# A change to a kernel

A Trainium2 kernel in Tile for eight cores. Each change is traced through the code before it is run; then its result is given, and at the end why.

## The inputs

From the reference program:

~~~python
D_MODEL = 2048
BATCH = 1
SEQ = 256
DEPTH = 2
CHUNK = 64
EPS = 1e-6
A_BLOCK = 128
A_GROUPS = 4
A_WIDTH = D_MODEL // 2
A_GROUP_DIM = A_WIDTH // A_GROUPS
B_WINDOWS = (2, 4, 8, 16)
B_GROUPS = len(B_WINDOWS)
B_WIDTH = D_MODEL // 2
B_GROUP_DIM = B_WIDTH // B_GROUPS
EVEN_IN = 2 * A_WIDTH + B_WIDTH
EVEN_MIX = A_WIDTH + B_WIDTH
C_HEADS = 16
C_HEAD_DIM = 128
C_WIDTH = C_HEADS * C_HEAD_DIM
Q_BLOCK = 128
ODD_IN = 3 * C_WIDTH + C_HEADS
D_FF = 5632
CONV_WIDTH = 3
N_EVEN = (DEPTH + 1) // 2
N_ODD = DEPTH // 2
kernel_name = 'hybrid_gmlp_pool_fox_encoder'
_drawn_inputs = setup_float32
def setup_float32(seed: int = 0) -> dict:
    key = jax.random.key(0)
    ks = jax.random.split(key, 20)
    f32 = jnp.float32
    def nrm(k, shape, scale):
        return jax.random.normal(k, shape, f32) * scale
    return {
        'x': nrm(ks[0], (BATCH, SEQ, D_MODEL), 1.0),
        'norm_mix_g': 1.0 + nrm(ks[1], (DEPTH, D_MODEL), 0.05),
        'norm_ffn_g': 1.0 + nrm(ks[2], (DEPTH, D_MODEL), 0.05),
        'final_norm_g': 1.0 + nrm(ks[3], (D_MODEL,), 0.05),
        'w_in_even': nrm(ks[4], (N_EVEN, D_MODEL, EVEN_IN), D_MODEL ** -0.5),
        'ln_v_g': 1.0 + nrm(ks[5], (N_EVEN, A_GROUPS, A_GROUP_DIM), 0.05),
        'ln_v_b': nrm(ks[6], (N_EVEN, A_GROUPS, A_GROUP_DIM), 0.02),
        'w_spatial': nrm(ks[7], (N_EVEN, A_GROUPS, A_BLOCK, A_BLOCK), A_BLOCK ** -0.5),
        'b_spatial': 1.0 + nrm(ks[8], (N_EVEN, A_GROUPS, A_BLOCK), 0.1),
        'w_pool': nrm(ks[9], (N_EVEN, B_GROUPS, B_GROUP_DIM, B_GROUP_DIM), B_GROUP_DIM ** -0.5),
        'pool_scale': 1.0 + nrm(ks[10], (N_EVEN, B_WIDTH), 0.1),
        'w_out_even': nrm(ks[11], (N_EVEN, EVEN_MIX, D_MODEL), EVEN_MIX ** -0.5),
        'w_in_odd': nrm(ks[12], (N_ODD, D_MODEL, ODD_IN), D_MODEL ** -0.5),
        'b_forget': jax.random.uniform(ks[13], (N_ODD, C_HEADS), f32, 1.0, 5.0),
        'w_out_odd': nrm(ks[14], (N_ODD, C_WIDTH, D_MODEL), C_WIDTH ** -0.5),
        'w_up': nrm(ks[15], (DEPTH, D_MODEL, 2 * D_FF), D_MODEL ** -0.5),
        'conv_w': nrm(ks[16], (DEPTH, CONV_WIDTH, 2 * D_FF), CONV_WIDTH ** -0.5),
        'conv_b': nrm(ks[17], (DEPTH, 2 * D_FF), 0.02),
        'w_down': nrm(ks[18], (DEPTH, D_FF, D_MODEL), D_FF ** -0.5),
    }
def setup_float32(seed=0):
    import zlib
    import numpy as np
    out = dict(_drawn_inputs(seed))
    spreads = {}
    factors = {'ln_v_g': 3.074, 'ln_v_b': 7.312, 'conv_b': 3.409}
    for name, (base, spread) in spreads.items():
        noise = np.random.default_rng([zlib.crc32(name.encode()), seed]).standard_normal(out[name].shape)
        drawn = base * np.exp(spread * noise) if base else spread * noise
        out[name] = __import__('jax').numpy.asarray(drawn.astype(out[name].dtype))
    for name, factor in factors.items():
        out[name] = (out[name] * factor).astype(out[name].dtype)
    return out
def setup_inputs():
    return {k: jnp.asarray(v).astype(jnp.bfloat16) for k, v in setup_float32(0).items()}
~~~

## The kernel

This version passes the check below.

~~~python
import numpy as np
import ml_dtypes
from concourse import mybir
import concourse.bass as bass
bf = mybir.dt.bfloat16
f32 = mybir.dt.float32
AF = mybir.ActivationFunctionType
ALU = mybir.AluOpType
AX = mybir.AxisListType
ET = mybir.EngineType
GROUPS = [list(range(8))]
D, KB, T = 2048, 16, 128
FF, FC = 5632, 704
EPS = 1e-6
WINDOWS = (2, 4, 8, 16)
def input_shard_spec():
    ab = ("core_a", "core_b")
    al = ("core_a", "core_b", "hbm")
    return {
        "w_spatial": (None, ab, None, None),
        "b_spatial": (None, ab, None),
        "ln_v_g": (None, ab, None),
        "ln_v_b": (None, ab, None),
        "w_pool": (None, ab, None, None),
        "pool_scale": (None, ab),
        "w_out_odd": (None, al, None),
        "w_down": (None, al, None),
    }
def _tables():
    b16 = ml_dtypes.bfloat16
    k = np.arange(128)
    ident = np.eye(128)
    neg_u = -(k[:, None] <= k[None, :]).astype(np.float64)
    neg_1 = -np.ones((128, 128))
    mask = np.where(k[None, :] > k[:, None], -1e30, 0.0)
    m32 = np.arange(32)
    sel = [((k[:, None] % 16 == m32[None, :] % 16) & (m32[None, :] // 16 == c)) for c in range(2)]
    oh = np.zeros((128, 4, 128))
    for n in range(4):
        for c in range(2):
            for j in range(4):
                oh[n * 8 + c * 4 + j, n, (k // 32 == j) & ((k % 32) // 16 == c)] = 1
    const = np.concatenate([neg_u, neg_1, mask], axis=1).astype(b16)
    sel = np.concatenate(sel, axis=1).astype(b16)
    oh = oh.reshape(128, 512)[0:32].astype(b16)
    e = ((k[:, None] % 16 == k[None, :] % 16) / D).astype(np.float32)
    tab = np.zeros((8, 128, 5, 128), b16)
    for core in range(8):
        if core % 2 == 0:
            tab[core, :, 0] = ident
            continue
        w = WINDOWS[core // 2]
        s, t = k[:, None], k[None, :]
        cnt = np.minimum(k + 1, w)
        inside = ((s <= t) & (s > t - w)).astype(np.float64)
        b0 = inside / cnt - ident
        hi = b0.astype(b16)
        tab[core, :, 1] = hi
        tab[core, :, 2] = b0 - hi.astype(np.float64)
        tab[core, :, 3] = inside / w - ident
        tab[core, :, 4] = (s - 128 > t - w) / w
    return ident.astype(b16), const, sel, oh, e, tab
def kernel(tc, ins, outs):
    from contextlib import ExitStack
    with ExitStack() as st:
        _body(tc, tc.nc, ins, outs[0], st)
def _sync_dep(tc, frm, to, why):
    tc.add_manual_dep(frm.ins, to.ins.name, mybir.DependencyInfo(mybir.DependencyClass.Sync, mybir.DependencyReason.DATA), reason=why)
class _Side:
    def __init__(self, gen):
        self.gen, self.ready, self.done, self.result = gen, 0.0, False, None
    def step(self, weave):
        try:
            cost, wait = next(self.gen)
            weave.t += cost
            self.ready = weave.t + wait
        except StopIteration as e:
            self.done, self.result = True, e.value
class _Weave:
    def __init__(self):
        self.t, self.sides = 0.0, []
    def start(self, gen):
        s = _Side(gen)
        s.step(self)
        self.sides.append(s)
        return s
    def tick(self, cost):
        self.t += cost
        for s in self.sides:
            while not s.done and s.ready <= self.t:
                s.step(self)
        self.sides = [s for s in self.sides if not s.done]
    def finish(self, side):
        while not side.done:
            self.t = max(self.t, side.ready)
            self.tick(0.0)
        return side.result
def _body(tc, nc, ins, out, st):
    pid = nc.sync.partition_id()
    gpid = nc.gpsimd.partition_id()
    ident_np, const_np, sel_np, oh_np, e_np, tab_np = _tables()
    sel_d = nc.inline_tensor(sel_np, name="tab_sel")
    oh_d = nc.inline_tensor(oh_np, name="tab_oh")
    ident_d = nc.inline_tensor(ident_np, name="tab_ident")
    const_d = nc.inline_tensor(const_np, name="tab_const")
    e_d = nc.inline_tensor(e_np, name="tab_e")
    tab_d = nc.inline_tensor(tab_np, name="tab_core")
    wp = st.enter_context(tc.sbuf_pool(name="weights", bufs=1))
    ap_ = st.enter_context(tc.sbuf_pool(name="acts", bufs=1))
    sc = st.enter_context(tc.sbuf_pool(name="scratch", bufs=2))
    ps_mm = st.enter_context(tc.psum_pool(name="ps_mm", bufs=4))
    ps_tr = st.enter_context(tc.psum_pool(name="ps_tr", bufs=3))
    ps_f = st.enter_context(tc.psum_pool(name="ps_f", bufs=1))
    def mm_tile():
        return ps_mm.tile([128, 512], f32, name="mm")
    def tr_tile():
        return ps_tr.tile([128, 4, 128], bf, name="tr")
    x = ins["x"]
    W = _Weave()
    big = []
    limit = [4000]
    def load(dst, src, kb, after=None):
        i = nc.sync.dma_start(out=dst, in_=src)
        acc = 0
        for j, k in reversed(big):
            acc += k
            if acc >= limit[0]:
                _sync_dep(tc, i, j, "load window")
                break
        if gate[0] is not None:
            _sync_dep(tc, i, gate[0], "load gate")
        big.append((i, kb))
        return i
    gate = [None]
    xin = [sc.tile([128, D], bf, name=f"xin{n}", tag="psum_out") for n in range(2)]
    idt = ap_.tile([128, 128], bf, name="idt")
    ident = idt[:]
    g0row = ap_.tile([16, 128], bf, name="g0row")
    nc.gpsimd.dma_start(out=idt[:], in_=ident_d[:, :])
    nc.scalar.dma_start(out=xin[0][:, 0:1024], in_=x[0, 0:128, 0:1024])
    nc.scalar.dma_start(out=xin[0][:, 1024:2048], in_=x[0, 0:128, 1024:2048])
    nc.scalar.dma_start(out=g0row[:], in_=ins["norm_mix_g"][0].rearrange("(k p) -> k p", p=128))
    nc.scalar.preload_act_table_set("gelu_and_others")
    wsr = ap_.tile([128, 128], bf, name="wsr")
    bsr = ap_.tile([128, 1], bf, name="bsr")
    craw = ap_.tile([8, 2, 704], bf, name="craw")
    for v in range(2):
        nc.gpsimd.dma_start(out=craw[0:6, v, :], in_=ins["conv_w"].rearrange("l j c -> j l c")[:, :, bass.ds(gpid * FC + v * FF, FC)])
        nc.gpsimd.dma_start(out=craw[6:8, v, :], in_=ins["conv_b"][:, bass.ds(gpid * FC + v * FF, FC)])
    grow = ap_.tile([32, 256], bf, name="grow")
    nc.gpsimd.dma_start(out=grow[0:16, :], in_=ins["norm_ffn_g"].rearrange("l (r f) -> (l r) f", f=256))
    nc.gpsimd.dma_start(out=grow[16:24, :], in_=ins["norm_mix_g"][1].rearrange("(r f) -> r f", f=256))
    nc.gpsimd.dma_start(out=grow[24:32, :], in_=ins["final_norm_g"].rearrange("(r f) -> r f", f=256))
    wie = ins["w_in_even"][0].rearrange("(k p) n -> p k n", p=128)
    lng = ap_.tile([128, 256], bf, name="lng")
    lnb = ap_.tile([128, 256], bf, name="lnb")
    win = {}
    for c, base in (("v", (pid // 2) * 256 + 1024), ("u", (pid // 2) * 256 + (pid % 2) * 2048)):
        win[c] = []
        for q in range(2):
            w = wp.tile([128, 8, 256], bf, name=f"win{c}{q}")
            load(w[:], wie[:, 8 * q:8 * q + 8, bass.ds(base, 256)], 512)
            win[c].append(w)
        if c == "v":
            load(wsr[:], ins["w_spatial"][0, 0], 32)
            load(lng[:], ins["ln_v_g"][0, 0].partition_broadcast(128), 64)
            load(lnb[:], ins["ln_v_b"][0, 0].partition_broadcast(128), 64)
    load(xin[1][:], x[0, 128:256, :], 512)
    with nc.allow_non_contiguous_dma(reason="128 biases"):
        load(bsr[:], ins["b_spatial"][0].rearrange("o p -> p o"), 16)
    tab = ap_.tile([128, 5, 128], bf, name="tab")
    load(tab[:], tab_d[bass.ds(pid, 1)].squeeze(0), 160)
    wpl = ap_.tile([128, 2, 256], bf, name="wpl")
    load(wpl[:], ins["w_pool"][0, 0].rearrange("(c p) o -> p c o", p=128), 128)
    pscr = ap_.tile([128, 256], bf, name="pscr")
    load(pscr[:], ins["pool_scale"][0].partition_broadcast(128), 64)
    xob = sc.tile([128, D], bf, name="xob", tag="ag", bufs=1)
    for n in range(2):
        load(xob[32 * n:32 * n + 16, :], x[0, bass.ds(pid * 16 + n * 128, 16), :], 64)
    selt = ap_.tile([128, 64], bf, name="selt")
    load(selt[:], sel_d[:, :], 32)
    sel = [selt[:, 0:32], selt[:, 32:64]]
    em = ap_.tile([128, 128], f32, name="em")
    load(em[:], e_d[:, :], 64)
    oht = ap_.tile([32, 512], bf, name="oht")
    load(oht[:], oh_d[:, :], 16)
    onehot = oht[:].rearrange("p (n m) -> p n m", n=4)
    wo_e = [wp.tile([128, D], bf, name=f"woe{i}") for i in range(2)]
    for i in range(2):
        load(wo_e[i][:], ins["w_out_even"][0][bass.ds((pid // 2) * 256 + (pid % 2) * 1024 + i * 128, 128), :], 512)
    ct = ap_.tile([128, const_np.shape[1]], bf, name="ct")
    neg_u1 = ct[:, 0:256]
    neg_u = ct[:, 0:128]
    cmask = ct[:, 256:384]
    bfr = ap_.tile([128, 2], bf, name="bfr")
    gn = ap_.tile([128, 4, 256], bf, name="gn")
    G_FFN0, G_FFN1, G_MIX1, G_FINAL = range(4)
    limit[0] = 900
    def load_up(l, ch, t):
        src = ins["w_up"][l].rearrange("(k p) n -> p k n", p=128)
        o, wd, nk = ((0, 256, 8), (256, 448, 4))[ch]
        t[ch] = [[], []]
        for q in range(16 // nk):
            for v in range(2):
                w = wp.tile([128, nk, wd], bf, name=f"up{ch}{v}_{q}")
                load(w[:], src[:, q * nk:q * nk + nk, bass.ds(pid * FC + v * FF + o, wd)], 128 * nk * wd * 2 // 1024)
                t[ch][v].append(w)
                yield
    def up_w(t, v, m, k, width=128):
        ch, o = (0, m * 128) if m < 2 else (1, (m - 2) * 128)
        nk = 8 if ch == 0 else 4
        return t[ch][v][k // nk][:, k % nk, o:o + width]
    def down_tile(l, i):
        alias = ["winv0", "winv1", "winu0", "winu1", "woe0", "woe1"]
        w = wp.tile([128, D], bf, name=f"dn{l}_{i}", tag=f"dn{i}" if l == 0 else alias[i])
        if i == 5:
            nc.vector.memset(w[0:64, 0:1024], 0.0)
            nc.vector.memset(w[0:64, 1024:2048], 0.0)
        return w
    pad = down_tile(0, 5)
    def load_down(l):
        tiles = []
        for i in range(6):
            w = pad if (l, i) == (0, 5) else down_tile(l, i)
            if i < 5:
                load(w[:], ins["w_down"][l, i * 128:i * 128 + 128, :], 512)
            else:
                load(w[64:128, :], ins["w_down"][l, 640:704, :], 256)
            tiles.append(w)
        return tiles
    def load_in_odd():
        src = ins["w_in_odd"][0].rearrange("(k p) n -> p k n", p=128)
        tiles = {}
        wf = wp.tile([128, KB, 2], bf, name="wiof")
        with nc.allow_non_contiguous_dma(reason="two forget columns"):
            load(wf[:], src[:, :, bass.ds(pid * 2 + 3 * 2048, 2)], 64)
        for s in (2, 0, 1):
            tiles[s] = []
            for q in range(2):
                w = wp.tile([128, 8, 256], bf, name=f"wio{s}_{q}")
                load(w[:], src[:, 8 * q:8 * q + 8, bass.ds(pid * 256 + s * 2048, 256)], 512)
                tiles[s].append(w)
        tiles['f'] = wf
        return tiles
    up, dn = {0: {}, 1: {}}, {}
    mhalf = ap_.tile([128, 1], f32, name="mhalf")
    nc.vector.memset(mhalf[:], -0.5)
    def rstd_of(dst, src, scale, eps=EPS):
        v = sc.tile([128, 1], f32, name="rs_v")
        nc.vector.tensor_scalar(v[:], src, scale, eps, ALU.mult, ALU.add)
        nc.gpsimd.tensor_tensor(dst, v[:], mhalf[:], ALU.pow)
    hts = {}
    def new_ht(n):
        h = sc.tile([128, KB, T + 2], bf, name="ht", bufs=3)
        if n == 0:
            nc.vector.memset(h[:, :, 0:2], 0.0)
        else:
            nc.vector.tensor_copy(h[:, :, 0:2], hts[0][:, :, T:T + 2])
        hts[n] = h
        return h
    xres = [ap_.tile([128, 256], f32, name=f"xres{n}") for n in range(2)]
    wst = ap_.tile([128, 128], bf, name="wst")
    bs = ap_.tile([128, 1], f32, name="bs")
    wps = ap_.tile([128, 2, 256], bf, name="wps")
    bfg = ap_.tile([128, 2], f32, name="bfg")
    cc = ap_.tile([128, 11, 8], f32, name="cc")
    gt0 = ap_.tile([128, KB], f32, name="gt0")
    def setup_even():
        t1 = tr_tile()
        nc.tensor.transpose(t1[:, 0, :], wsr[:], ident)
        nc.vector.tensor_copy(wst[:], t1[:, 0, :])
        nc.vector.memset(wst[64:128, 0:64], 0.0)
        nc.vector.tensor_copy(bs[:], bsr[:])
    def setup_wps():
        nc.vector.tensor_tensor(wps[:], wpl[:], pscr[:].unsqueeze(1).to_broadcast([128, 2, 256]), ALU.mult)
    def setup_late():
        for i in range(0, 4, 2):
            m = mm_tile()
            for a in range(2):
                nc.tensor.matmul(m[:, a * 256:a * 256 + 256], onehot[0:32, i + a, :], grow[:], start=True, stop=True)
            nc.vector.tensor_copy(gn[:, i:i + 2, :].rearrange("p a b -> p (a b)"), m[:])
        m = mm_tile()
        for n in range(2):
            for c in range(2):
                for j in range(4):
                    o = c * 1024 + j * 256
                    nc.tensor.matmul(m[32 * j:32 * j + 32, n * 256:n * 256 + 256], sel[c][32 * n:32 * n + 16, :], xob[32 * n:32 * n + 16, o:o + 256], start=c == 0, stop=c == 1, tile_position=(32 * n, 32 * j), skip_group_check=True)
            nc.vector.tensor_copy(xres[n][:], m[:, n * 256:n * 256 + 256])
    def setup_conv():
        t2 = tr_tile()
        t2v = t2[:].rearrange("p a b -> p (a b)")
        for m in range(5):
            nc.tensor.transpose(t2v[:, 16 * m:16 * m + 8], craw[:, 0, m * 128:m * 128 + 128], ident[0:8, 0:8])
            nc.tensor.transpose(t2v[:, 16 * m + 8:16 * m + 16], craw[:, 1, m * 128:m * 128 + 128], ident[0:8, 0:8])
        nc.tensor.transpose(t2v[0:64, 80:88], craw[:, 0, 640:704], ident[0:8, 0:8])
        nc.tensor.transpose(t2v[64:128, 80:88], craw[:, 1, 640:704], ident[0:8, 0:8])
        nc.vector.tensor_copy(cc[:].rearrange("p a b -> p (a b)"), t2v[:, 0:88])
    delay = [0.0]
    def exchange(n, p_t, gi, last=False, sent=None):
        r = sc.tile([128, D], bf, name="rcv", tag="rcv", bufs=1)
        with tc.collective(replica_groups=GROUPS, shared_outs=[r[:]], sems=1, stream=f"fold{n}") as col:
            (rs_,) = col.sems
            inc = col.remote_dma_broadcast_einops(r[:], p_t[:], remote_sem=rs_, rearrange="R (S p) f -> S (R p) f")
            col.wait_inc(rs_, inc, acquire=[r[:]])
        yield 0.0, 3.0 + delay[0]
        f = ps_f.tile([128, 512], f32, name="fold")
        for c in range(2):
            for j in range(4):
                o = c * 1024 + j * 256
                nc.tensor.matmul(f[32 * j:32 * j + 32, 0:256], sel[c], r[:, o:o + 256], start=c == 0, stop=c == 1, tile_position=(0, 32 * j), skip_group_check=True)
        xr = xres[n]
        nc.vector.tensor_tensor(xr[:], f[:, 0:256], xr[:], ALU.add)
        yield 0.4, 0.4
        junk = sc.tile([128, 256], bf, name="junk2", bufs=1)
        ssq = sc.tile([128, 1], f32, name="ssq2")
        nc.scalar.activation(junk[:], xr[:], AF.Square, accum_out=ssq[:])
        xg = sc.tile([128, 256], f32, name="xg", bufs=1)
        nc.vector.tensor_tensor(xg[:], xr[:], gn[:, gi, :], ALU.mult)
        yield 0.0, 0.5
        nc.tensor.matmul(f[:, 256:257], em[:], ssq[:], start=True, stop=True, skip_group_check=True)
        rs = sc.tile([128, 1], f32, name="rs2")
        rstd_of(rs[:], f[:, 256:257], 1.0)
        yield 0.2, 0.8
        h = sc.tile([32, 1024], bf, name="hsend", bufs=1)
        for j in range(4):
            dst, src, sca = h[:, 256 * j:256 * j + 256], xg[32 * j:32 * j + 32, :], rs[32 * j:32 * j + 32]
            if j % 2 == 0:
                done = nc.scalar.activation(dst, src, AF.Copy, scale=sca)
            else:
                nc.vector.tensor_scalar(dst, src, sca, None, ALU.mult)
        a = sc.tile([128, D], bf, name="ag", bufs=1)
        with tc.collective(replica_groups=GROUPS, shared_outs=[a[:]], sems=1, stream=f"norm{n}") as col:
            (rs_,) = col.sems
            inc = col.remote_dma_broadcast_einops(a[:], h[:], remote_sem=rs_, repeat="R (c p) f -> S (R p) (c f)", sizes={"c": 2})
            col.wait_inc(rs_, inc, acquire=[a[:]])
        if sent is not None:
            sent(done)
        if last:
            nc.sync.dma_start(out=out[0, n * 128:n * 128 + 128, :], in_=a[:])
            return None
        yield 0.0, 3.0 + delay[0]
        ht = new_ht(n)
        for b in range(4):
            t = tr_tile()
            for i in range(4):
                kk = 4 * b + i
                nc.tensor.transpose(t[:, i, :], a[:, kk * 128:kk * 128 + 128], ident)
            dst = ht[:, 4 * b:4 * b + 4, 2:T + 2]
            if b % 2 == 0:
                nc.vector.tensor_copy(dst, t[:])
            else:
                nc.scalar.activation(dst, t[:], AF.Copy)
            yield 0.3, 0.3
        return ht
    evac = [None]
    def out_proj(lhs, rhs):
        p_t = sc.tile([128, D], bf, name="psum_out", tag="psum_out")
        nk = len(lhs)
        for pair in range(2):
            ms = [mm_tile() for _ in range(2)]
            for i in range(2):
                o = (2 * pair + i) * 512
                for k in range(nk - 1):
                    nc.tensor.matmul(ms[i][:], lhs[k], rhs[k][:, o:o + 512], start=k == 0, stop=False)
                W.tick(0.265 * (nk - 1))
            for i in range(2):
                o = (2 * pair + i) * 512
                nc.tensor.matmul(ms[i][:], lhs[nk - 1], rhs[nk - 1][:, o:o + 512], start=nk == 1, stop=True)
                if i == 0:
                    nc.vector.tensor_copy(p_t[:, o:o + 512], ms[i][:])
                else:
                    evac[0] = nc.scalar.activation(p_t[:, o:o + 512], ms[i][:], AF.Copy)
            W.tick(0.53)
        return p_t
    class Even:
        p_keep = {}
        def __init__(self, n):
            self.n = n
        def norm(self):
            junk = sc.tile([128, D], bf, name="junk", tag="rcv", bufs=1)
            ssq = sc.tile([128, 1], f32, name="ssq")
            nc.scalar.activation(junk[:], xin[self.n][:], AF.Square, accum_out=ssq[:])
            self.ssq = ssq
        def rstd(self):
            self.rs = sc.tile([128, 1], f32, name="rsx")
            rstd_of(self.rs[:], self.ssq[:], 1.0 / D)
        def xt(self, parts=(0, 1, 2, 3)):
            n = self.n
            if parts[0] == 0:
                self.ht = sc.tile([128, KB, T + 2], bf, name="ht", bufs=3)
            for b in parts:
                t = tr_tile()
                for i in range(4):
                    kk = 4 * b + i
                    nc.tensor.transpose(t[:, i, :], xin[n][:, kk * 128:kk * 128 + 128], ident)
                nc.vector.tensor_tensor(self.ht[:, 4 * b:4 * b + 4, 2:T + 2], t[:], gt0[:, 4 * b:4 * b + 4].unsqueeze(2).to_broadcast([128, 4, 128]), ALU.mult)
                W.tick(0.3)
        def mm(self, c, halves=(0, 1)):
            if halves[0] == 0:
                self.m = mm_tile()
            for q in halves:
                for k in range(8 * q, 8 * q + 8):
                    nc.tensor.matmul(self.m[:, 0:256], self.ht[:, k, 2:T + 2], win[c][q][:, k % 8, :], start=k == 0, stop=k == KB - 1)
                W.tick(1.05)
        def v(self):
            zv = sc.tile([128, 256], f32, name="zv", bufs=1)
            nc.scalar.activation(zv[:], self.m[:, 0:256], AF.Gelu, scale=self.rs[:])
            bst = sc.tile([128, 6], f32, name="bst")
            nc.vector.bn_stats(bst[:], zv[:])
            mv = sc.tile([128, 2], f32, name="mv")
            nc.vector.bn_aggr(mv[:], bst[:])
            vn = sc.tile([128, 256], f32, name="vn", bufs=1)
            rs = sc.tile([128, 1], f32, name="rsv")
            rstd_of(rs[:], mv[:, 1:2], 1.0)
            nc.vector.scalar_tensor_tensor(vn[:], zv[:], mv[:, 0:1], lng[:], ALU.subtract, ALU.mult)
            self.vl = sc.tile([128, 256], bf, name="vl")
            nc.vector.scalar_tensor_tensor(self.vl[:], vn[:], rs[:], lnb[:], ALU.mult, ALU.add)
        def u(self):
            pt = sc.tile([128, 256], bf, name="ptok")
            self.p_keep[self.n] = pt
            nc.scalar.activation(pt[:], self.m[:, 0:256], AF.Copy, scale=self.rs[:])
            self.ut = sc.tile([128, 256], bf, name="ut")
            nc.scalar.activation(self.ut[:], self.m[:, 0:256], AF.Gelu, scale=self.rs[:])
        def gate(self):
            g = mm_tile()
            nc.tensor.matmul(g[:, 0:256], wst[:], self.vl[:], start=True, stop=True)
            self.ya = sc.tile([128, 256], bf, name="ya")
            nc.vector.scalar_tensor_tensor(self.ya[:], g[:, 0:256], bs[:], self.ut[:], ALU.add, ALU.mult)
            W.tick(0.15)
        def pool(self):
            n = self.n
            d = mm_tile()
            bands = [(0, 1), (0, 2)] if n == 0 else [(1, 3), (0, 4)]
            for i in range(2):
                for a, (src, b) in enumerate(bands):
                    nc.tensor.matmul(d[:, i * 128:i * 128 + 128], self.p_keep[src][:, i * 128:i * 128 + 128], tab[:, b, :], start=a == 0, stop=a == 1)
            self.d = sc.tile([128, 2, 128], bf, name="dpool")
            nc.scalar.activation(self.d[:].rearrange("p a b -> p (a b)"), d[:, 0:256], AF.Copy)
            W.tick(0.27)
        def combine(self):
            y = mm_tile()
            for i in range(2):
                cs = slice(i * 128, i * 128 + 128)
                for a in range(2):
                    nc.tensor.matmul(y[:, cs], wps[:, a, cs], self.d[:, a, :], start=a == 0, stop=False)
                nc.tensor.matmul(y[:, cs], self.ya[:, cs], tab[:, 0, :], start=False, stop=True)
            self.yt = sc.tile([128, 2, 128], bf, name="yt")
            for i in range(2):
                if i == 0:
                    nc.vector.tensor_copy(self.yt[:, i, :], y[:, 0:128])
                else:
                    nc.scalar.activation(self.yt[:, i, :], y[:, 128:256], AF.Copy)
            W.tick(0.4)
        def project(self):
            return out_proj([self.yt[:, 0, :], self.yt[:, 1, :]], wo_e)
    act5 = [[ap_.tile([128, 128], bf, name=f"act5_{l}_{n}") for n in range(2)] for l in range(2)]
    for l in range(2):
        for n in range(2):
            nc.vector.memset(act5[l][n][0:64, :], 0.0)
    held = []
    def flush(keep=0):
        while len(held) > keep:
            held.pop(0)()
    def conv(dst, psum, l, m, then=None):
        tap = lambda j: cc[:, m, 2 * j + l:2 * j + l + 1]
        c1 = sc.tile([128, 128], f32, name="cv1", bufs=3)
        nc.scalar.activation(c1[:], psum[:, 2:130], AF.Identity, scale=tap(2), bias=tap(3))
        c2 = sc.tile([128, 128], f32, name="cv2", bufs=3)
        nc.vector.scalar_tensor_tensor(c2[:], psum[:, 1:129], tap(1), c1[:], ALU.mult, ALU.add)
        def last():
            nc.vector.scalar_tensor_tensor(dst, psum[:, 0:128], tap(0), c2[:], ALU.mult, ALU.add)
            if then is not None:
                then()
        flush()
        held.append(last)
    def ffn_up(l, n, ht, blocks):
        lhs = []
        for m in blocks:
            if m < 5:
                cg = sc.tile([128, 128], f32, name="cg", bufs=2)
                cvv = sc.tile([128, 128], bf, name="cvv", bufs=3)
                sg = sc.tile([128, 128], bf, name="sg", bufs=3)
                ac = sc.tile([128, 128], bf, name=f"act{m}")
                after = (lambda sg=sg, cg=cg: nc.scalar.activation(sg[:], cg[:], AF.Silu),
                         lambda sg=sg, cvv=cvv, ac=ac: nc.vector.tensor_tensor(ac[:], sg[:], cvv[:], ALU.mult))
                for half, dst in enumerate((cg, cvv)):
                    m_t = mm_tile()
                    for k in range(KB):
                        nc.tensor.matmul(m_t[:, 0:130], up_w(up[l], half, m, k), ht[:, k, :], start=k == 0, stop=k == KB - 1)
                        if k % 8 == 7:
                            W.tick(0.54)
                    conv(dst[:], m_t[:, 0:130], l, 2 * m + half, after[half])
                lhs.append(ac[:])
            else:
                m_t = mm_tile()
                for k in range(KB):
                    for half in range(2):
                        nc.tensor.matmul(m_t[64 * half:64 * half + 64, 0:130], up_w(up[l], half, m, k, 64), ht[:, k, :], start=k == 0, stop=k == KB - 1, tile_position=(0, 64 * half), skip_group_check=True)
                    if k % 8 == 7:
                        W.tick(0.54)
                cg = sc.tile([128, 128], f32, name="cg", bufs=2)
                sg = sc.tile([128, 128], f32, name="sg5", bufs=1)
                ac = act5[l][n]
                def after5(cg=cg, sg=sg, ac=ac):
                    nc.scalar.activation(sg[64:128, :], cg[0:64, :], AF.Silu)
                    nc.vector.tensor_tensor(ac[64:128, :], sg[64:128, :], cg[64:128, :], ALU.mult)
                conv(cg[:], m_t[:, 0:130], l, 10, after5)
                lhs.append(ac[:])
        flush()
        return lhs
    kv = {}
    def odd(n, ht):
        mv = mm_tile()
        for k in range(KB):
            nc.tensor.matmul(mv[:, 0:2], ht[:, k, 2:T + 2], wio['f'][:, k, :], start=k == 0, stop=k == KB - 1)
        W.tick(0.6)
        z = sc.tile([128, 2], f32, name="fz")
        nc.vector.tensor_tensor(z[:], mv[:, 0:2], bfg[:], ALU.add)
        e = sc.tile([128, 2], f32, name="fe")
        nc.vector.tensor_scalar(e[:], z[:], -1.0, None, ALU.mult)
        nc.vector.tensor_tensor(e[:], z[:], e[:], ALU.min)
        nc.scalar.activation(e[:], e[:], AF.Exp)
        l1 = sc.tile([128, 2], f32, name="fl")
        nc.scalar.activation(l1[:], e[:], AF.Ln, bias=1.0)
        lf = sc.tile([128, 2], f32, name="flf")
        nc.vector.scalar_tensor_tensor(lf[:], z[:], 0.0, l1[:], ALU.min, ALU.subtract)
        hi = sc.tile([128, 2, 128], bf, name="lhi")
        nc.vector.tensor_copy(hi[:], lf[:].unsqueeze(2).to_broadcast([128, 2, 128]))
        lo = sc.tile([128, 2, 128], bf, name="llo")
        nc.vector.tensor_tensor(lo[:], lf[:].unsqueeze(2).to_broadcast([128, 2, 128]), hi[:], ALU.subtract)
        m2 = mm_tile()
        for k in range(KB):
            nc.tensor.matmul(m2[:, 0:256], ht[:, k, 2:T + 2], wio[2][k // 8][:, k % 8, :], start=k == 0, stop=k == KB - 1)
            if k % 4 == 3:
                W.tick(0.53)
        vt = sc.tile([128, 2, 128], bf, name="vt")
        nc.scalar.activation(vt[:].rearrange("p a b -> p (a b)"), m2[:, 0:256], AF.Copy)
        qt = sc.tile([128, 2, 128], bf, name="qt")
        kt = sc.tile([128, 2, 128], bf, name="kt")
        kv[n] = (kt, vt, hi, lo)
        kl = 128 * (n + 1)
        ss = []
        for a in range(2):
            for b in range(2):
                m1 = mm_tile()
                for k in range(KB):
                    nc.tensor.matmul(m1[:, 0:128], wio[b][k // 8][:, k % 8, a * 128:a * 128 + 128], ht[:, k, 2:T + 2], start=k == 0, stop=k == KB - 1)
                    if k % 8 == 7:
                        W.tick(0.53)
                if b == 0:
                    nc.scalar.activation(qt[:, a, :], m1[:, 0:128], AF.Copy, scale=128.0 ** -0.5)
                else:
                    nc.vector.tensor_copy(kt[:, a, :], m1[:, 0:128])
            if a == 0:
                continue
            for h in range(2):
                ss.append(logits(n, h, qt, hi, lo))
        pbs = [softmax(ss[h], kl) for h in range(2)]
        W.tick(2.2)
        att = []
        pts = []
        for h in range(2):
            t = tr_tile()
            for b in range(n + 1):
                nc.tensor.transpose(t[:, b, :], pbs[h][:, b * 128:b * 128 + 128], ident)
            ptt = sc.tile([128, 2, 128], bf, name="ptt")
            if h == 0:
                nc.vector.tensor_copy(ptt[:, 0:n + 1, :], t[:, 0:n + 1, :])
            else:
                nc.scalar.activation(ptt[:, 0:n + 1, :], t[:, 0:n + 1, :], AF.Copy)
            pts.append(ptt)
        for h in range(2):
            o = mm_tile()
            for b in range(n + 1):
                nc.tensor.matmul(o[:, 0:128], kv[b][1][:, h, :], pts[h][:, b, :], start=b == 0, stop=b == n)
            at = sc.tile([128, 128], bf, name=f"att{h}")
            if h == 0:
                nc.vector.tensor_copy(at[:], o[:, 0:128])
            else:
                nc.scalar.activation(at[:], o[:, 0:128], AF.Copy)
            att.append(at[:])
            W.tick(0.5)
        return out_proj(att, wo_o)
    def logits(n, a, qt, hi, lo):
        s = mm_tile()
        for b in range(n + 1):
            nc.tensor.matmul(s[:, b * 128:b * 128 + 128], qt[:, a, :], kv[b][0][:, a, :], start=b == 0, stop=False, skip_group_check=True)
        if n == 1:
            for x_ in kv[0][2:]:
                nc.tensor.matmul(s[:, 0:256], x_[:, a, :], neg_u1, start=False, stop=False, skip_group_check=True)
        dg = s[:, n * 128:n * 128 + 128]
        for x_ in (hi, lo):
            nc.tensor.matmul(dg, x_[:, a, :], neg_u, start=False, stop=False, skip_group_check=True)
        nc.tensor.matmul(dg, ident, cmask, start=False, stop=True, skip_group_check=True)
        W.tick(0.4)
        return s
    def softmax(s, kl):
        mx = sc.tile([128, 1], f32, name="mx")
        nc.vector.reduce_max(mx[:], s[:, 0:kl], axis=AX.X)
        nc.vector.tensor_scalar(mx[:], mx[:], -1.0, None, ALU.mult)
        pe = sc.tile([128, 256], f32, name="pe", bufs=2)
        sm = sc.tile([128, 1], f32, name="smx")
        nc.scalar.activation(pe[:, 0:kl], s[:, 0:kl], AF.Exp, bias=mx[:], accum_out=sm[:])
        nc.vector.reciprocal(sm[:], sm[:])
        pb = sc.tile([128, 256], bf, name="pb")
        nc.vector.tensor_scalar(pb[:, 0:kl], pe[:, 0:kl], sm[:], None, ALU.mult)
        return pb
    def program():
        t0 = tr_tile()
        nc.tensor.transpose(t0[:, 0, 0:KB], g0row[:], ident[0:16, 0:16])
        nc.vector.tensor_copy(gt0[:], t0[:, 0, 0:KB])
        e0, e1 = Even(0), Even(1)
        def some(gen, k):
            for _ in range(k):
                next(gen, None)
        upA0, upB0 = load_up(0, 0, up[0]), load_up(0, 1, up[0])
        def some_gated(instr, *counts):
            gate[0] = instr
            for gen, k in zip((upA0, upB0), counts):
                some(gen, k)
            gate[0] = None
        def rest(instr):
            some_gated(instr, 0, 9)
            dn[0] = load_down(0)
            load(ct[:], const_d[:, :], 100)
            load(bfr[:], ins["b_forget"][0, bass.ds(pid * 2, 2)].partition_broadcast(128), 8)
            wio.update(load_in_odd())
            for i in range(2):
                wo_o.append(wp.tile([128, D], bf, name=f"woo{i}"))
                load(wo_o[i][:], ins["w_out_odd"][0, i * 128:i * 128 + 128, :], 512)
        limit[0] = 900
        t0 = tr_tile()
        e0, e1 = Even(0), Even(1)
        e0.norm()
        nc.tensor.transpose(t0[:, 0, 0:KB], g0row[:], ident[0:16, 0:16])
        nc.vector.tensor_copy(gt0[:], t0[:, 0, 0:KB])
        e0.xt()
        e0.rstd()
        e0.mm("v")
        e0.v()
        setup_even()
        e0.mm("u")
        e0.u()
        e0.gate()
        e1.xt((0, 1, 2))
        e0.pool()
        e1.xt((3,))
        setup_wps()
        e1.norm()
        e1.rstd()
        e0.combine()
        setup_late()
        e1.mm("v")
        e1.v()
        e1.mm("u", (0,))
        some(upA0, 2)
        x0 = W.start(exchange(0, e0.project(), G_FFN0, sent=lambda i: some_gated(i, 0, 2)))
        some_gated(evac[0], 2)
        e1.mm("u", (1,))
        e1.u()
        e1.gate()
        W.tick(0.5)
        e1.pool()
        W.tick(0.8)
        e1.combine()
        W.tick(0.6)
        x1 = W.start(exchange(1, e1.project(), G_FFN0, sent=rest))
        some_gated(evac[0], 0, 2)
        setup_conv()
        nc.scalar.preload_act_table_set("silu_and_others")
        delay[0] = 1.0
        A = (0, 1)
        h0 = W.finish(x0)
        a0 = ffn_up(0, 0, h0, A)
        h1 = W.finish(x1)
        a1 = ffn_up(0, 1, h1, A)
        some(load_up(1, 0, up[1]), 9)
        a0 += ffn_up(0, 0, h0, (2, 3, 4, 5))
        a1 += ffn_up(0, 1, h1, (2, 3))
        x0 = W.start(exchange(0, out_proj(a0, dn[0]), G_MIX1))
        a1 += ffn_up(0, 1, h1, (4, 5))
        some(load_up(1, 1, up[1]), 9)
        dn[1] = load_down(1)
        x1 = W.start(exchange(1, out_proj(a1, dn[0]), G_MIX1))
        nc.scalar.preload_act_table_set("natural_log_exp_and_others")
        nc.vector.tensor_copy(bfg[:], bfr[:])
        h0 = W.finish(x0)
        y0 = W.start(exchange(0, odd(0, h0), G_FFN1))
        h1 = W.finish(x1)
        y1 = W.start(exchange(1, odd(1, h1), G_FFN1))
        nc.scalar.preload_act_table_set("silu_and_others")
        h0 = W.finish(y0)
        a0 = ffn_up(1, 0, h0, (0, 1, 2, 3, 4, 5))
        x0 = W.start(exchange(0, out_proj(a0, dn[1]), G_FINAL, True))
        h1 = W.finish(y1)
        a1 = ffn_up(1, 1, h1, (0, 1, 2, 3, 4, 5))
        x1 = W.start(exchange(1, out_proj(a1, dn[1]), G_FINAL, True))
        W.finish(x0)
        W.finish(x1)
    wio, wo_o = {}, []
    with tc.manual_schedule(engines={ET.PE, ET.Activation, ET.DVE}):
        program()
~~~

## The check

Each version is built for the chip and then run in the instruction-level simulator with its race detector on. The run must end, and the outputs must be finite and agree with the reference within bounds. A version can fail by a data race, a semaphore race, a deadlock, NaN or inf, wrong values, a read of memory that it has not written, or a refusal by the build. The simulator fills memory that was never written with NaN and refuses most reads of bytes that still belong to an earlier tile. Tile gives a tile its slot at its first write; tiles of one tag take their slots in the order in which the code first writes them, while other ready work may be reordered; a deadlock over slots is found when the kernel is built.

## Change 1, to the kernel above

~~~diff
--- before.py
+++ after.py
@@ -195,7 +195,7 @@
     bfr = ap_.tile([128, 2], bf, name="bfr")
     gn = ap_.tile([128, 4, 256], bf, name="gn")
     G_FFN0, G_FFN1, G_MIX1, G_FINAL = range(4)
-    limit[0] = 900
+    limit[0] = 880
     def load_up(l, ch, t):
         src = ins["w_up"][l].rearrange("(k p) n -> p k n", p=128)
         o, wd, nk = ((0, 256, 8), (256, 448, 4))[ch]
@@ -614,13 +614,8 @@
             for _ in range(k):
                 next(gen, None)
         upA0, upB0 = load_up(0, 0, up[0]), load_up(0, 1, up[0])
-        def some_gated(instr, *counts):
-            gate[0] = instr
-            for gen, k in zip((upA0, upB0), counts):
-                some(gen, k)
-            gate[0] = None
-        def rest(instr):
-            some_gated(instr, 0, 9)
+        def rest():
+            some(upB0, 9)
             dn[0] = load_down(0)
             load(ct[:], const_d[:, :], 100)
             load(bfr[:], ins["b_forget"][0, bass.ds(pid * 2, 2)].partition_broadcast(128), 8)
@@ -628,7 +623,7 @@
             for i in range(2):
                 wo_o.append(wp.tile([128, D], bf, name=f"woo{i}"))
                 load(wo_o[i][:], ins["w_out_odd"][0, i * 128:i * 128 + 128, :], 512)
-        limit[0] = 900
+        limit[0] = 880
         t0 = tr_tile()
         e0, e1 = Even(0), Even(1)
         e0.norm()
@@ -649,23 +644,21 @@
         e1.norm()
         e1.rstd()
         e0.combine()
+        e1.mm("v", (0,))
+        some(upA0, 4)
+        x0 = W.start(exchange(0, e0.project(), G_FFN0))
+        e1.mm("v", (1,))
+        e1.v()
         setup_late()
-        e1.mm("v")
-        e1.v()
-        e1.mm("u", (0,))
-        some(upA0, 2)
-        x0 = W.start(exchange(0, e0.project(), G_FFN0, sent=lambda i: some_gated(i, 0, 2)))
-        some_gated(evac[0], 2)
-        e1.mm("u", (1,))
+        e1.mm("u")
         e1.u()
         e1.gate()
-        W.tick(0.5)
         e1.pool()
-        W.tick(0.8)
+        W.tick(0.3)
         e1.combine()
-        W.tick(0.6)
-        x1 = W.start(exchange(1, e1.project(), G_FFN0, sent=rest))
-        some_gated(evac[0], 0, 2)
+        W.tick(0.3)
+        x1 = W.start(exchange(1, e1.project(), G_FFN0))
+        rest()
         setup_conv()
         nc.scalar.preload_act_table_set("silu_and_others")
         delay[0] = 1.0
~~~

### Trace

1. The diff, hunk by hunk.
- `limit[0] = 880` (twice) changes the byte window in `load`.
- `some_gated` goes; `rest()` takes no argument and calls `some(upB0, 9)`, then the `w_down`, `ct`, `bfr`, `wio` and `wo_o` loads as before.
- `e1.mm("v")` is split around `e0.project()`; all four `upA0` loads precede that projection. This touches tag `mm` (4 PSUM slots) and the `up0*` tiles.
- `setup_late()`, which writes `gn` and `xres` and reads `xob`, moves behind the start of exchange 0.
- `e1.mm("u")` becomes whole, and the pacing ticks shrink.
- `x1` starts without `sent`, and `rest()` follows it directly.

2. Window 880. `upA0` loads are 128·8·256·2/1024 = 512 KB, so two make 1024, which passes either limit. `upB0` loads are 128·4·448·2/1024 = 448 KB; two make 896, below 900 but above 880, so a load now hangs on the second-previous load instead of the third. `for j, k in reversed(big)` only finds loads already appended, so every edge points backwards. No cycle arises.

3. Removed gates. What did each gate order? `_sync_dep(tc, i, gate[0], "load gate")` tied loads to an evacuation or to the `hsend` activation. The gated destinations are layer 0's `up{ch}{v}_{q}`, `dn*`, `wio*`, `woo*`, `ct` and `bfr`. Each is the first tile in its own tag of a `bufs=1` pool, or has only the earlier `pad` memset on the same tile. No older reader needs protecting. `gate = [None]` still exists, so `if gate[0] is not None` is simply false; `sent` defaults to None, so `if sent is not None` skips the call. Nothing undefined is read.

4. Generator counts. `load_up(0, 0)` has nk=8, so q runs 0..1 and v 0..1: 4 loads, and `some(upA0, 4)` issues all of them. `load_up(0, 1)` has nk=4, so 8 loads; nine `next(gen, None)` calls exhaust it. `up_w` therefore finds `t[0][v][0..1]` and `t[1][v][0..3]` before `ffn_up(0, 0, h0, A)`. `dn[0]`, `wio` and `wo_o` are filled by `rest()` well before their first use.

5. Open accumulation and PSUM slots. `e1.mm("v", (0,))` opens tile A with k=0..7, `start` on k=0. `out_proj` then takes tiles P0, P1, P2, P3 while A stays open until `e1.mm("v", (1,))`. Could P3 need A's slot, with A's closing matmul behind P3 on PE? Slots come from a free pool: A, P0, P1 and P2 hold the four, and P3 waits for the evacuation of P0 or P1. Those are `nc.vector.tensor_copy` and the ACT copy, both issued in pair 0 and reading the results of matmuls already issued. The wait is met. A sits in its own bank, and the Trainium skill's PSUM page confines a `first_mm` clear to the output's 2 KiB bank, so the projection's starts do not clear A's bits. The second half has `start` false, `stop` at k=15.

6. Does `self.m` stay the right tile? `halves[0] == 0` is false for `(1,)`, so A is reused; `e1.v()` reads it before `e1.mm("u")` rebinds `self.m`.

7. `setup_late` against exchange 0: is `xres` or `gn` read before it is written? Let T be the weave time at `W.start`. The generator runs to its first yield, ready at T+3.0 (`delay[0]` is 0). `e1.mm("v", (1,))` ticks to T+1.05; `e1.v()` and `setup_late()` add no tick. `e1.mm("u")` ticks to T+2.10, then T+3.15, and only there is the fold traced, with `nc.vector.tensor_tensor(xr[:], f[:, 0:256], xr[:], ALU.add)`. `xres[0]` and `xres[1]` were written earlier by the copies in `setup_late`, on the same DVE and tracked by tile. `gn` is read one step later. The margin is 1.95 of a fixed count, not of measured time.

8. `xob` shares tag `ag`, `bufs=1`, with the later `a`. The last read of `xob` is in `setup_late`. When is `a` traced? Fold at 3.15, cost 0.4, ready 3.95. Gate and pool bring 3.97: the Square step, ready 4.47. The 0.3 tick gives 4.27, combine 4.67: the rstd step, then 4.87, ready 5.67. The 0.3 tick gives 5.17; `out_proj` ticks to 5.435 and 5.965: `hsend` and `a` are traced there. That is after the `xob` reads, so the slot release precedes.

9. `rcv`, `bufs=1`: both `junk` tiles, then r0, then r1. `e1.norm()` precedes exchange 0, and the r0 reads are traced at 3.15, before x1 starts near 6.76. The slot passes in order. `fold` in `ps_f` is one slot; x0's last use of it is its rstd read, at 4.67, before x1's fold.

10. `psum_out` has two slots, holding xin0 and xin1. e0's `p_t` needs xin0 released: its readers are `e0.norm` and `e0.xt`, both earlier. e1's needs xin1: `e1.xt` and `e1.norm` are earlier too.

11. Second use of `ag`. Is a0 fully read when a1 is traced? x0 resumes at 8.965. Its four transpose groups run at 8.965, 9.565, 10.265 and 10.865, with x1's fold at 9.865 and x1's Square step at 11.165, ready 11.665. x0 finishes at 11.465, before x1 reaches its rstd and `a` steps. `hts[0]` exists before `new_ht(1)`.

12. Cross-core waits. `e1.v()`'s `pow` on GpSimd now follows exchange 0's collective in the code. If Pool had to wait there, the wait would be for peers' `e0.project()` and for peers' `junk` release, both ahead of the collective on every core. The same code runs on all eight, with both ahead of the wait, so no circle forms. The internals of `tc.collective` are left out.

13. PE and DVE order around `setup_late`: its three `mm` tiles are evacuated by DVE copies; A is freed by the Gelu in `e1.v()` just before, so at most one older tile is live. No new operand shape or engine appears, and tag sizes are unchanged, so space does not move.

14. Weighing. The riskiest move is `setup_late()` behind exchange 0's start; the fold at T+3.15 comes after it, closed by the ticks of `e1.mm("u")`. The open tile across the projection closes by the free slots of `mm`. The rest is load pacing. The forecast is that the version passes.

Verdict before the run: it passes the check (chance of passing: 90 in 100).

### Result

The version passed the check.

## Why change 1 passed

A near version read memory that it had not written, or went out of bounds:

~~~text
concourse.bass_interp.WorkerFailure: Worker process crashed during simulation: 1 (exit code 1), 2 (exit code 1), 3 (exit code 1), 4 (exit code 1), 5 (exit code 1), 6 (exit code 1), 7 (exit code 1)
Worker 1 raised RuntimeError: Attempt to read data for sbuf tensor xres0_178 (id: 34) accessed memory that's uninitialized
(The other workers' errors are in this exception's `raised`, and on stderr.)
~~~

From that version to this one:

~~~diff
--- before.py
+++ after.py
@@ -650,6 +650,6 @@
         e1.mm("v", (1,))
         e1.v()
+        setup_late()
         e1.mm("u")
-        setup_late()
         e1.u()
         e1.gate()
~~~

The place nearest to breaking is `setup_late()`, now behind `W.start(exchange(0, ...))`. It fills `xres[n]`, and the exchange's fold reads it back: `nc.vector.tensor_tensor(xr[:], f[:, 0:256], xr[:], ALU.add)`. The generator is resumed only by ticks, so the weave's fixed counts set the program order.

With T at the start, the fold is ready at T+3.0. `e1.mm("v", (1,))` brings T+1.05, and `e1.v()` and `setup_late()` tick nothing. `e1.mm("u")` then brings T+2.10 and T+3.15, where the fold is emitted, after the copies `nc.vector.tensor_copy(xres[n][:], ...)`.

The near version calls `e1.mm("u")` first. The same counts put the fold inside that call, ahead of `setup_late()`. Its message, a read of uninitialized `xres0_178`, names no instruction, but that add is the only read of `xres[0]` that the near version places ahead of `setup_late()`. The later write in the code cannot supply an earlier read.

The deciding rule comes from the code: a side generator's read is emitted at the tick that resumes it, so its producer must be called before that tick. The message confirms it. In the passing kernel before the change, `setup_late()` preceded the start of exchange 0.

The trace in hindsight. Step 7 decided it: it placed the fold at T+3.15, behind `setup_late()`, with 1.95 to spare, and the near version's failure on `xres0` bears that order out. Steps 3, 8, 9 and 11 contain errors, though their conclusions stand. Step 3 lists `dn*`, `wio*`, `woo*`, `ct` and `bfr` as gated, but `some_gated` sets `gate[0]` back to None before `rest` reaches those loads, so only `up*` loads carried a gate. Step 8 counts one 0.265 tick per pair of `out_proj`, while `W.tick(0.265 * (nk - 1))` stands inside `for i in range(2)`: the ticks reach 5.435 and 5.70, and `hsend` and `a` are traced at 5.70. By the same recount x1 starts at 7.29, not near 6.76 as step 9 has it. In step 11 the transpose groups run at 8.70, 9.30, 9.90 and 10.50, x1's fold at 10.80, and x0 finishes at 11.20, before x1's Square step. The tick times of step 7 hold, as do the 512 and 448 KB loads of step 2, the load counts of step 4 and the three `mm` tiles of step 13. Step 12 rested on the left-out internals of `tc.collective`; the settled fact that `col.wait_inc` by default executes nothing and holds no engine removes the wait it feared from that call. The pass settles the check's view of slots and removed gates; the chip was not run.

To carry over. When a setup call moves behind the start of a tick-driven generator, add up the tick costs to the generator's first read and check that every buffer it reads is written by a call placed before that tick.
